# A change to a kernel

A Trainium2 kernel in Tile for eight cores. Each change is traced through the code before it is run; then its result is given, and at the end why.

## The reference

~~~python
import jax, jax.numpy as jnp
from jax import lax
import numpy as np
D_MODEL = 2048
BATCH = 1
SEQ = 256
DEPTH = 1
D_MIX = D_MODEL
D_FOX = D_MIX // 2
D_HGRN = D_MIX - D_FOX
FOX_HEADS = 8
FOX_HEAD_DIM = D_FOX // FOX_HEADS
HGRN_EXPAND = 128
HGRN_HEADS = D_HGRN // HGRN_EXPAND
HGRN_DV = D_HGRN // HGRN_HEADS
D_FF = 5632
CONV_WIDTH = 3
PLE_DIM = 256
Q_BLOCK = 128
CHUNK = 64
EPS = 1e-6
OFF_FOX_K = D_FOX
OFF_FOX_V = 2 * D_FOX
OFF_FOX_F = 3 * D_FOX
OFF_HG_Q = OFF_FOX_F + FOX_HEADS
OFF_HG_F = OFF_HG_Q + D_HGRN
OFF_HG_I = OFF_HG_F + D_HGRN
OFF_HG_G = OFF_HG_I + D_HGRN
N_IN = OFF_HG_G + D_HGRN
kernel_name = 'fox_hgrn2_parallel_hybrid_block'
def rms_norm(x, g):
    xf = x.astype(jnp.float32)
    y = xf * lax.rsqrt(jnp.mean(xf * xf, axis=-1, keepdims=True) + EPS)
    return (y * g.astype(jnp.float32)).astype(x.dtype)
def forgetting_attention(q, k, v, f_logit):
    b, s, h, dh = q.shape
    scale = dh ** -0.5
    c = jnp.cumsum(jax.nn.log_sigmoid(f_logit.astype(jnp.float32)), axis=1).transpose(0, 2, 1)
    qh = q.transpose(0, 2, 1, 3)
    kh = k.transpose(0, 2, 1, 3)
    vh = v.transpose(0, 2, 1, 3)
    outs = []
    for blk in range(s // Q_BLOCK):
        q0 = blk * Q_BLOCK
        q1 = q0 + Q_BLOCK
        logits = jnp.einsum('bhqd,bhkd->bhqk', qh[:, :, q0:q1], kh[:, :, :q1]).astype(jnp.float32) * scale
        logits = logits + c[:, :, q0:q1, None] - c[:, :, None, :q1]
        causal = (q0 + jnp.arange(Q_BLOCK))[:, None] >= jnp.arange(q1)[None, :]
        probs = jax.nn.softmax(jnp.where(causal, logits, -jnp.inf), axis=-1)
        outs.append(jnp.einsum('bhqk,bhkd->bhqd', probs.astype(v.dtype), vh[:, :, :q1]))
    o = jnp.concatenate(outs, axis=2)
    return o.transpose(0, 2, 1, 3).reshape(b, s, h * dh)
def hgrn2_recurrence(q, k, v, log_f):
    b, s, h, dk = q.shape
    dv = v.shape[-1]
    n = s // CHUNK
    def to_chunks(t):
        return t.astype(jnp.float32).reshape(b, n, CHUNK, h, t.shape[-1]).transpose(1, 0, 3, 2, 4)
    tri = jnp.arange(CHUNK)[:, None] >= jnp.arange(CHUNK)[None, :]
    def step(state, xs):
        qc, kc, vc, gc = xs
        cum = jnp.cumsum(gc, axis=2)
        o_inter = jnp.einsum('bhtk,bhkv->bhtv', qc * jnp.exp(cum), state)
        rel = jnp.where(tri[:, :, None], cum[:, :, :, None, :] - cum[:, :, None, :, :], -jnp.inf)
        scores = jnp.einsum('bhtk,bhsk,bhtsk->bhts', qc, kc, jnp.exp(rel))
        o_intra = jnp.einsum('bhts,bhsv->bhtv', scores, vc)
        last = cum[:, :, -1:, :]
        new_state = jnp.exp(last[:, :, 0, :])[..., None] * state + jnp.einsum('bhsk,bhsv->bhkv', kc * jnp.exp(last - cum), vc)
        return new_state, o_inter + o_intra
    state0 = jnp.zeros((b, h, dk, dv), jnp.float32)
    _, o = lax.scan(step, state0, (to_chunks(q), to_chunks(k), to_chunks(v), to_chunks(log_f)))
    return o.transpose(1, 0, 3, 2, 4).reshape(b, s, h, dv).astype(q.dtype)
def hgrn_lower_bounds(w_lb):
    cum = jnp.cumsum(jax.nn.softmax(w_lb.astype(jnp.float32), axis=0), axis=0)
    return cum - cum[0:1]
def token_mixer(h, w_in, b_f, lb, g_o, w_out):
    b, s, _ = h.shape
    z = h @ w_in
    fox_shape = (b, s, FOX_HEADS, FOX_HEAD_DIM)
    q_a = z[..., :OFF_FOX_K].reshape(fox_shape)
    k_a = z[..., OFF_FOX_K:OFF_FOX_V].reshape(fox_shape)
    v_a = z[..., OFF_FOX_V:OFF_FOX_F].reshape(fox_shape)
    f_a = z[..., OFF_FOX_F:OFF_HG_Q] + b_f
    y_fox = forgetting_attention(q_a, k_a, v_a, f_a)
    hg_shape = (b, s, HGRN_HEADS, HGRN_EXPAND)
    hv_shape = (b, s, HGRN_HEADS, HGRN_DV)
    q_b = z[..., OFF_HG_Q:OFF_HG_F]
    f_b = z[..., OFF_HG_F:OFF_HG_I].astype(jnp.float32)
    i_b = z[..., OFF_HG_I:OFF_HG_G]
    g_b = z[..., OFF_HG_G:]
    log_f = jnp.logaddexp(jnp.log(lb), jnp.log1p(-lb) + jax.nn.log_sigmoid(f_b))
    k_b = (1.0 - lb) * jax.nn.sigmoid(-f_b)
    o_b = hgrn2_recurrence(q_b.reshape(hg_shape), k_b.reshape(hg_shape), i_b.reshape(hv_shape), log_f.reshape(hg_shape))
    o_b = rms_norm(o_b, g_o) * jax.nn.silu(g_b.reshape(hv_shape))
    y = jnp.concatenate([y_fox, o_b.reshape(b, s, D_HGRN)], axis=-1)
    return y @ w_out
def conv_ffn(h, w_up, conv_w, conv_b, w_down):
    s = h.shape[1]
    u = h @ w_up
    u_pad = jnp.pad(u, ((0, 0), (CONV_WIDTH - 1, 0), (0, 0)))
    u = sum(conv_w[j] * u_pad[:, j:j + s] for j in range(CONV_WIDTH)) + conv_b
    gate, up = jnp.split(u, 2, axis=-1)
    return (jax.nn.silu(gate) * up) @ w_down
def setup_float32(seed: int = 0) -> dict:
    key = jax.random.key(0)
    ks = jax.random.split(key, 20)
    f32 = jnp.float32
    def nrm(k, shape, fan_in):
        return jax.random.normal(k, shape, f32) * fan_in ** -0.5
    def gain(k, shape):
        return 1.0 + 0.01 * jax.random.normal(k, shape, f32)
    return {
        'x': jax.random.normal(ks[0], (BATCH, SEQ, D_MODEL), f32),
        'p': jax.random.normal(ks[1], (DEPTH, BATCH, SEQ, PLE_DIM), f32),
        'g_mix_pre': gain(ks[2], (DEPTH, D_MODEL)),
        'w_in': nrm(ks[3], (DEPTH, D_MODEL, N_IN), D_MODEL),
        'b_fox_f': jax.random.uniform(ks[4], (DEPTH, FOX_HEADS), f32, minval=1.0, maxval=4.0),
        'w_hgrn_lb': 0.1 * jax.random.normal(ks[5], (DEPTH, D_HGRN), f32),
        'g_hgrn_out': gain(ks[6], (DEPTH, HGRN_DV)),
        'w_out': nrm(ks[7], (DEPTH, D_MIX, D_MODEL), D_MIX),
        'g_mix_post': gain(ks[8], (DEPTH, D_MODEL)),
        'g_ffn_pre': gain(ks[9], (DEPTH, D_MODEL)),
        'w_up': nrm(ks[10], (DEPTH, D_MODEL, 2 * D_FF), D_MODEL),
        'conv_w': nrm(ks[11], (DEPTH, CONV_WIDTH, 2 * D_FF), CONV_WIDTH),
        'conv_b': 0.01 * jax.random.normal(ks[12], (DEPTH, 2 * D_FF), f32),
        'w_down': nrm(ks[13], (DEPTH, D_FF, D_MODEL), D_FF),
        'g_ffn_post': gain(ks[14], (DEPTH, D_MODEL)),
        'g_ple_in': gain(ks[15], (DEPTH, D_MODEL)),
        'w_ple_gate': nrm(ks[16], (DEPTH, D_MODEL, D_MODEL), D_MODEL),
        'w_ple_proj': nrm(ks[17], (DEPTH, PLE_DIM, D_MODEL), PLE_DIM),
        'g_ple_post': gain(ks[18], (DEPTH, D_MODEL)),
    }
def reference_float32(x, p, g_mix_pre, w_in, b_fox_f, w_hgrn_lb, g_hgrn_out, w_out, g_mix_post,
              g_ffn_pre, w_up, conv_w, conv_b, w_down, g_ffn_post,
              g_ple_in, w_ple_gate, w_ple_proj, g_ple_post):
    lbs = hgrn_lower_bounds(w_hgrn_lb)
    h = x
    for i in range(DEPTH):
        mix = token_mixer(rms_norm(h, g_mix_pre[i]), w_in[i], b_fox_f[i], lbs[i], g_hgrn_out[i], w_out[i])
        h = h + rms_norm(mix, g_mix_post[i])
        ff = conv_ffn(rms_norm(h, g_ffn_pre[i]), w_up[i], conv_w[i], conv_b[i], w_down[i])
        h = h + rms_norm(ff, g_ffn_post[i])
        e = p[i] @ w_ple_proj[i]
        gate = jax.nn.sigmoid(rms_norm(h, g_ple_in[i]) @ w_ple_gate[i])
        h = h + rms_norm(e * gate, g_ple_post[i])
    return h
_drawn_inputs = setup_float32
def setup_float32(seed=0):
    import zlib
    import numpy as np
    out = dict(_drawn_inputs(seed))
    spreads = {}
    factors = {'g_mix_pre': 3.495,
     'g_hgrn_out': 34.377,
     'g_mix_post': 35.768,
     'g_ffn_pre': 40.4,
     'conv_b': 41.867,
     'g_ffn_post': 184.293,
     'g_ple_in': 175.018,
     'g_ple_post': 200.0}
    for name, (base, spread) in spreads.items():
        noise = np.random.default_rng([zlib.crc32(name.encode()), seed]).standard_normal(out[name].shape)
        drawn = base * np.exp(spread * noise) if base else spread * noise
        out[name] = __import__('jax').numpy.asarray(drawn.astype(out[name].dtype))
    for name, factor in factors.items():
        out[name] = (out[name] * factor).astype(out[name].dtype)
    return out
def setup_inputs():
    return {k: jnp.asarray(v).astype(jnp.bfloat16) for k, v in setup_float32(0).items()}
def reference(**inputs):
    out = reference_float32(**{k: v.astype(jnp.float32) for k, v in inputs.items()})
    return jax.tree.map(lambda v: v.astype(jnp.bfloat16), out)
~~~

## The kernel

This version passes the check below. Parts that the changes do not touch are left out, as marked.

~~~python
import numpy as np
import concourse.bass as bass
from concourse import mybir
from concourse.libnrt import PhysicalAddress, get_dma_mask_from_physical, logical_to_physical_core_id
ACTF = mybir.ActivationFunctionType
ALU = mybir.AluOpType
AX = mybir.AxisListType
BF = mybir.dt.bfloat16
HF = mybir.dt.float16
F32 = mybir.dt.float32
EPS = 1e-6
D = 2048
G8 = [list(range(8))]
HS = (64, 32, 16, 8, 4, 2, 1)
def input_shard_spec():
    a = ("core_a", "core_b", "hbm")
    c = ("hbm", "core_a", "core_b")
    return {
        "x": (None, None, "hbm"),
        "w_in": (None, "hbm", None),
        "g_mix_pre": (None, "hbm"),
        "w_out": (None, None, c),
        "w_down": (None, a, None),
        "w_ple_gate": (None, None, c),
        "w_ple_proj": (None, None, c),
        "g_mix_post": (None, c),
        "g_ffn_pre": (None, c),
        "g_ffn_post": (None, c),
        "g_ple_in": (None, c),
        "g_ple_post": (None, c),
    }
def _constants():
    t = np.arange(128)
    s = t[:, None]
    cols = [s > t]
    for h in HS:
        mid = t - t % (2 * h) + h - 1
        lower = (t % (2 * h)) < h
        cols.append(np.where(lower, (s > t) & (s <= mid), (s > mid) & (s <= t)))
    cols.append(s <= t)
    s32, t32 = np.arange(128)[:, None] % 32, np.arange(32)[None, :]
    for h in HS[2:]:
        same = (s32 // (2 * h)) == (t32 // (2 * h))
        cols.append(same & (s32 % (2 * h) < h) & (t32 % (2 * h) >= h))
    cols.append(s32 == t32)
    cols.append(np.where(s < t, -1e30, 0.0))
    return np.concatenate(cols, axis=1).astype(mybir.dt.np(BF))
def kernel(tc, ins, outs):
    nc = tc.nc
    pid = nc.sync.partition_id()
    E = mybir.EngineType
    with (
        tc.sbuf_pool(name="sb", bufs=1) as sb,
        tc.sbuf_pool(name="wk", bufs=2) as wk,
        tc.psum_pool(name="ps", bufs=1) as pp,
        tc.manual_schedule(engines={E.PE, E.Activation, E.DVE, E.Pool, E.SP}),
    ):
        _body(tc, nc, ins, outs, pid, sb, wk, pp)
def _body(tc, nc, ins, outs, pid, sb, wk, pp):
    act, vec, pool, pe, sp = nc.scalar, nc.vector, nc.gpsimd, nc.tensor, nc.sync
    share = {"fs00": "Yh0", "fs01": "Yf0", "fs10": "Yh1", "fs11": "Yf1", "fr00": "w_k", "fr01": "w_hg",
             "fr10": "w_v", "fr11": "x", "HP00": "w_hf", "HP01": "w_if", "HP10": "w_hq", "HP11": "w_q", "OT0": "EK", "OT1": "EQ", "HG": "EB",  "w_mx": "hT",
             "w_g": "w_o", "aT0": "prod", "uc0": "cst", "cb0": "snd0", "cb1": "snd1", "cb2": "snd2",
             "mg_m0": "r_hf", "mg_m1": "r_hq", "h_m0": "gg", "h_m1": "ge", "mg_f0": "r_k", "mg_f1": "r_hg",
             "h_f0": "r_v", "h_f1": "r_if", "t_z0": "gs", "t_z1": "ro", "u_z0": "r_q", "u_z1": "rB", "z0": "zt", "z1": "ab",
             "t_q": "t_hq", "t_k": "t_hq", "t_hg": "t_hq"}
    def S(name, shape, dt=BF):
        return sb.tile(shape, dt, name=name, tag=share.get(name, name))
    def W(name, shape, dt=BF):
        return wk.tile(shape, dt, name=name)
    def P(bank, name, shape, dt=F32):
        return pp.tile(shape, dt, name=name, tag=f"b{bank}")
    def mm(out, lhsT, rhs, start, stop):
        return pe.matmul(out, lhsT, rhs, start=start, stop=stop, skip_group_check=True)
    def after(inst, other):
        tc.add_manual_dep(inst.ins, other.ins.name,
                          mybir.DependencyInfo(mybir.DependencyClass.Sync, mybir.DependencyReason.DATA),
                          reason="placed by hand")
    slot_of = [(j % 4) * 2 + j // 4 for j in range(8)]
    epst = S("epst", [128, 1], F32)
    vec.memset(epst[:], EPS)
    def rsqrt(out, ssum, n):
        act.activation(out, ssum, ACTF.Ln, scale=1.0 / n, bias=epst[:])
        act.activation(out, out, ACTF.Exp, scale=-0.5)
    pair = pid // 2
    x = S("x", [128, 2, 1024])
    xsrc = ins["x"][0].rearrange("(a p) f -> p a f", p=128)
    for a in range(2):
        act.dma_start(out=x[:, a, :], in_=xsrc[:, a, :])
    act.preload_act_table_set("natural_log_exp_and_others")
    gv = S("gv", [13, 128])
    sp.dma_start(out=gv[0:8, :], in_=ins["g_mix_pre"][0].rearrange("(k f) -> k f", f=128))
    const = nc.inline_tensor(_constants(), name="mix_consts")
    cst = S("cst", list(const.shape))
# ... lines 95 to 97 left out
    c_cau = cst[:, 1344:1472]
    win = ins["w_in"][0].rearrange("(kt p) n -> p kt n", p=128)
    def load_in(name, off, gate=None, n=256):
        t = S(name, [128, 8, n])
        d = sp.dma_start(out=t[:, :, 0:256], in_=win[:, :, bass.ds(pair * 256 + off, 256)])
        if gate is not None:
            after(d, gate)
        return t
    w_hf = load_in("w_hf", 4104)
    w_hq = load_in("w_hq", 3080)
    mine = {e: e.partition_id() % 2 for e in (act, vec)}
    other = {e: (e.partition_id() + 1) % 2 for e in (act, vec)}
    ident = S("ident", [128, 128])
    pool.memset(ident[:], 1.0)
    pool.affine_select(ident[:], ident[:], pattern=[[1, 128]], base=0, channel_multiplier=-1,
                       compare_op=ALU.is_equal, fill=0.0)
    identf = S("identf", [128, 128], F32)
    pool.tensor_copy(identf[:], ident[:])
    identh = S("identh", [128, 128], HF)
    pool.tensor_copy(identh[:], ident[:])
    onec = S("onec", [128, 256])
# ... lines 119 to 122 left out
    def warm(bank, n):
        pw = P(bank, "pwarm", [128, 256])
        for _ in range(n):
            mm(pw[:], c_one, onec[:], True, True)
    AT = S("AT", [128, 2, 128], HF)
    pool.memset(AT[:], 0.0)
    Yh = [S(f"Yh{b}", [128, 8, 128], HF) for b in range(2)]
    Yf = [S(f"Yf{b}", [128, 8, 128], HF) for b in range(2)]
    STm = [S(f"STm{b}", [128, 8, 3], F32) for b in range(2)]
    H = [S(f"H{b}", [128, 8, 256], HF) for b in range(2)]
    fs = [[S(f"fs{b}{p}", [128, 8, 128]) for p in range(2)] for b in range(2)]
    def gather(cc, sem, dst, src):
        send(cc, sem, dst, src)()
    def send(cc, sem, dst, src):
        inc = cc.remote_dma_broadcast_einops(dst, src, remote_sem=sem, repeat="R p f -> S p R f")
        return lambda: cc.wait_inc(sem, inc, acquire=[dst])
    names = ("ss", "hf", "hq", "if", "q", "k", "hg", "v")
    width = {"ss": 2, "if": 258}
    recv = {n: S("r_" + n, [128, width.get(n, 256)], F32) for n in names}
    flat = [t[:] for t in Yh + Yf] + [STm[0][:], STm[1][:], H[0][:], H[1][:]] + [recv[n][:] for n in names]
    with tc.collective(replica_groups=G8, shared_outs=flat, sems=len(flat)) as cc:
        def sendbuf(n):
            w = width.get(n, 256)
            return sb.tile([128, w], F32, name="s_" + n, tag=f"snd{names.index(n) % 3}")
        def swap(n, src):
            sem = cc.sems[8 + names.index(n)]
            for arm in tc.SwitchCoreId([mybir.EngineType.Pool], n=128):
                dst = logical_to_physical_core_id(arm.logical ^ 1, arm.node_id_4, trn_type="TRN2")
                pa = PhysicalAddress.from_phys(dst)
                cc.remote_dma(recv[n][:], src[:], remote_sem=sem, pid=pa.pnc, routing_id=pa.rid,
                              dma_engine_mask=get_dma_mask_from_physical(arm.pa.phys, dst))
            cc.wait_inc(sem, 16, acquire=[recv[n][:]])
        ss = S("ss", [128, 2, 2], F32)
        s0 = S("s0", [128, 2], F32)
        rx = S("rx", [128, 2], F32)
        warm(5, 9)
        pg = P(6, "pg", [128, 8], BF)
        pe.transpose(pg[:], gv[0:8, :], ident[0:8, 0:8])
        gT = S("gT", [128, 8], F32)
        hT_ = S("hT", [128, 8, 256], HF)
        hT = [hT_[:, k, :] for k in range(8)]
        ptx = [P(g, f"ptx{g}", [128, 4, 128], BF) for g in range(4)]
        def evac(g):
            a, k0 = g // 2, 4 * (g % 2)
            o = hT_[:, k0 : k0 + 4, 128 * a : 128 * a + 128]
            if g != 1:
                vec.tensor_tensor(o, ptx[g][:], gT[:, k0 : k0 + 4].unsqueeze(2).to_broadcast([128, 4, 128]), ALU.mult)
            else:
                for k in range(4):
                    act.activation(o[:, k, :], ptx[g][:, k, :], ACTF.Copy, scale=gT[:, k0 + k : k0 + k + 1])
        for a in range(2):
            for kt in range(8):
                pe.transpose(ptx[2 * a + kt // 4][:, kt % 4, :], x[:, a, 128 * kt : 128 * kt + 128], ident[:])
        def square(a):
            ja = S(f"ja{a}", [128, 512])
            jv = S(f"jv{a}", [128, 512])
            act.activation(ja[:], x[:, a, 0:512], ACTF.Square, accum_out=ss[:, a, 0:1])
            return vec.scalar_tensor_tensor(jv[:], x[:, a, 512:1024], 1.0, x[:, a, 512:1024], ALU.mult, ALU.mult,
                                            accum_out=ss[:, a, 1:2])
        sq = square(0)
        vec.tensor_copy(gT[:], pg[:])
# ... lines 184 to 192 left out
        def tokmajor(bank, name, w, hook=None):
            ps = P(bank, name, [128, 2, 256])
            for b in range(2):
                if b and hook:
                    hook()
                for kt in range(8):
                    m = mm(ps[:, b, :], hT[kt][:, 128 * b : 128 * b + 128], w[:, kt, 0:256], b == 0 and kt == 0, kt == 7)
            return ps, m
        def featmajor(bank, name, w):
            ps = P(bank, name, [128, 2, 256])
            for h in range(2):
                for kt in range(8):
                    m = mm(ps[:, h, :], w[:, kt, 128 * h : 128 * h + 128], hT[kt], h == 0 and kt == 0, kt == 7)
            return ps, m
        def tok(ps, e, which, b=None):
            c = bass.ds(which[e] * 128, 128)
            return ps[:, :, c] if b is None else ps[:, b, c]
        def send_feat(n, ps):
            o = sendbuf(n)
            act.copy(o[:].unsqueeze(1), ps[:, bass.ds(other[act], 1), :])
            swap(n, o)
        def sum_feat(n, ps):
            t = S(f"t_{n}", [128, 256], F32)
            vec.tensor_tensor(t[:].unsqueeze(1), ps[:, bass.ds(mine[vec], 1), :], recv[n][:].unsqueeze(1), ALU.add)
            return t
# ... lines 218 to 268 left out
        zf = S("zf", [128, 2, 1], F32)
        vec.tensor_copy(s_if[:, 256:258].unsqueeze(2), pf[:, :, bass.ds(other[vec], 1)])
        vec.tensor_copy(zf[:], pf[:, :, bass.ds(mine[vec], 1)])
        act.activation(kk[:], zm[:], ACTF.Exp)
        qT = S("qT", [128, 2, 128], HF)
# ... lines 274 to 279 left out
        EB = S("EB", [128, 2, 8, 128], HF)
        for b in range(2):
            for c in range(2):
                pD = P(2 * b + c, f"pD{b}{c}", [128, 512])
                if b == 1 and c == 0:
                    mm(pD[:, 0:128], lf[:, b, :], c_pre, True, True)
                    mm(pD[:, 128:512], lf[:, b, :], c_seg[:, 128:512], True, True)
                else:
                    mm(pD[:], lf[:, b, :], c_seg[:, 512 * c : 512 * c + 512], True, True)
                act.activation(EB[:, b, 4 * c : 4 * c + 4, :].rearrange("p l t -> p (l t)"), pD[:], ACTF.Exp)
# ... lines 290 to 297 left out
        EK = S("EK", [128, 2, 8, 128], HF)
        EQ = S("EQ", [128, 2, 8, 128], HF)
        def products(e, b, c, which=(0, 1)):
            for dst, src, skip in [((EK, kT, 1), (EQ, qT, 0))[i] for i in which]:
                l0 = 1 if c == 0 and b == skip else 4 * c
                l1 = 4 * c + 4
                e.tensor_tensor(dst[:, b, l0:l1, :], EB[:, b, l0:l1, :],
                                src[:, b, :].unsqueeze(1).to_broadcast([128, l1 - l0, 128]), ALU.mult)
        ps_hg, m_hg = featmajor(4, "ps_hg", w_hg)
        send_feat("hg", ps_hg)
        products(vec, 0, 0)
        products(vec, 0, 1)
        fa = S("fa", [128, 2], F32)
        lff = S("lff", [128, 2], HF)
        zf_ = zf[:, :, 0]
        bfx = S("bfx", [128, 1], F32)
        vec.tensor_copy(bfx[:], bfox[:])
        vec.tensor_tensor(zf_, zf_, recv["if"][:, 256:258], ALU.add)
        for b in range(2):
            vec.tensor_scalar(zf[:, b, :], zf[:, b, :], rx[:, b : b + 1], bfx[:], ALU.mult, ALU.add)
        act.activation(fa[:], zf_, ACTF.Abs)
        act.activation(fa[:], fa[:], ACTF.Exp, scale=-1.0)
        act.activation(fa[:], fa[:], ACTF.Ln, bias=1.0)
        products(vec, 1, 0)
        products(vec, 1, 1)
        ps_k, m_k = featmajor(7, "ps_k", w_k)
        w_o = S("w_o", [128, 16, 256])
        osrc = ins["w_out"][0].rearrange("(kt p) n -> p kt n", p=128)
        def load_o(gate, q):
            d = sp.dma_start(out=w_o[:, 8 * q : 8 * q + 8, :], in_=osrc[:, 8 * q : 8 * q + 8, :])
            after(d, gate)
        load_o(m_hg, 0)
        load_o(m_k, 1)
        send_feat("k", ps_k)
        t_q = sum_feat("q", ps_q)
        fq = S("fq", [128, 256], HF)
        vec.scalar_tensor_tensor(fq[:], t_q[:], float(128 ** -0.5), rB[:], ALU.mult, ALU.mult)
        vec.tensor_scalar(zf_, zf_, 0.0, -1.0, ALU.min, ALU.mult)
        vec.tensor_tensor(lff[:], zf_, fa[:], ALU.add)
        iv = S("iv", [128, 2, 128], HF)
        r_i = recv["if"][:, 0:256].rearrange("p (b c) -> p b c", b=2)
        for b in range(2):
            vec.scalar_tensor_tensor(iv[:, b], tok(pz_if, vec, mine, b), rx[:, b : b + 1], r_i[:, b], ALU.mult, ALU.add)
# ... lines 341 to 346 left out
        for b in range(2):
            for g in range(4):
                sl = slice(32 * g, 32 * g + 32)
                mm(pAd[sl, b, 5, :], kT[:, b, sl], qT[:, b, sl], True, True)
                for l in range(5):
                    mm(pAd[sl, b, l, :], EK[:, b, 3 + l, sl], EQ[:, b, 3 + l, sl], True, True)
        pA = P(0, "pA", [128, 3, 128])
        for b in range(2):
# ... lines 355 to 360 left out
        vec.tensor_tensor(prod[:], pAd[:].rearrange("p b l t -> p b (l t)"),
                          c_msk.unsqueeze(1).to_broadcast([128, 2, 192]), ALU.mult)
        t_k = sum_feat("k", ps_k)
        vec.tensor_tensor(fk[:], t_k[:], rB[:], ALU.mult)
# ... lines 365 to 387 left out
        def hook():
            mm(pS[:, 0:128], fq[:, 0:128], fk[:, 0:128], False, True)
            mm(pS[:, 128:384], fq[:, 128:256], fk[:], False, True)
# ... lines 391 to 409 left out
        pO_ = pO[:].rearrange("p b t -> p (b t)")
        act.activation(osq[:], pO_, ACTF.Square)
        pR = P(1, "pR", [128, 256])
        mm(pR[:], c_one, osq[:], True, True)
# ... lines 414 to 428 left out
        PT = S("PT", [128, 3, 128], HF)
# ... lines 430 to 438 left out
        mm(pY[:, 1, :], vv[:, 1, :], PT[:, 2, :], False, True)
        yhg = S("yhg", [128, 256], HF)
        yfx = S("yfx", [128, 256], HF)
        y_hg = vec.tensor_tensor(yhg[:], gs[:], ro[:], ALU.mult)
        y_done = act.copy(yfx[:], pY[:].rearrange("p b t -> p (b t)"))
        for b in range(2):
            gather(cc, cc.sems[b], Yh[b][:], yhg[:, 128 * b : 128 * b + 128])
            gather(cc, cc.sems[2 + b], Yf[b][:], yfx[:, 128 * b : 128 * b + 128])
        warm(3, 14)
        def load(gate, out, in_):
            d = sp.dma_start(out=out, in_=in_)
            after(d, gate)
        w_u = S("w_u", [128, 16, 2, 704])
        usrc = ins["w_up"][0].rearrange("(kt p) n -> p kt n", p=128)
        def load_u(gate, c0, c1, q0, q1, n):
            for q in range(q0, q1):
                k, half = n * (q // 2), q % 2
                load(gate, w_u[:, k : k + n, half, c0:c1], usrc[:, k : k + n, bass.ds(pid * 704 + 5632 * half + c0, c1 - c0)])
        xo = S("xo", [128, 2, 256])
        gp = {n: S(n, [128, 256]) for n in ("g_mix_post", "g_ffn_post", "g_ple_post")}
        load(m_hg, xo[:], xsrc[:, :, bass.ds(pair * 256, 256)])
        load(m_hg, gp["g_mix_post"][:], ins["g_mix_post"][0:1, :].to_broadcast([128, 256]))
        cwr = S("cwr", [8, 704])
        pt = S("pt", [128, 2, 256])
        w_pr = S("w_pr", [128, 2, 256])
        for half in range(2):
            cols = bass.ds(pid * 704 + 5632 * half, 704)
            load(m_k, cwr[3 * half : 3 * half + 3, :], ins["conv_w"][0][:, cols])
            load(m_k, cwr[6 + half : 7 + half, :], ins["conv_b"][0:1, cols])
        load(m_k, pt[:], ins["p"][0, 0].rearrange("(a p) f -> p a f", p=128))
        load(m_k, w_pr[:], ins["w_ple_proj"][0].rearrange("(k p) n -> p k n", p=128))
        load_u(m_v, 0, 256, 0, 3, 4)
        load_u(y_done, 0, 256, 3, 5, 4)
        def stats(b, name, src, gpost, res):
            st = S(f"st_{name}{b}", [128, 3], F32)
            mg = S(f"mg_{name}{b}", [128, 256], F32)
            j1, j2, j3 = (W(f"j{i}", [128, 256]) for i in range(3))
            vec.tensor_tensor(mg[:], src, gpost, ALU.mult)
            act.activation(j1[:], src, ACTF.Square, accum_out=st[:, 0:1])
            vec.scalar_tensor_tensor(j2[:], mg[:], 2.0, res, ALU.mult, ALU.mult, accum_out=st[:, 1:2])
            m = act.activation(j3[:], mg[:], ACTF.Square, accum_out=st[:, 2:3])
            return st, mg, m
        def post_rstd(b, name, ST):
            rd = S(f"rd_{name}{b}", [128, 3], F32)
            r = S(f"r_{name}{b}", [128, 2], F32)
            vec.tensor_reduce(rd[:], ST[:].rearrange("p r f -> p f r"), AX.X, ALU.add)
            rsqrt(r[:, 0:1], rd[:, 0:1], D)
            return rd, r
        def pre_rstd(b, name, rd, r, ssq):
            q = S(f"q_{name}{b}", [128, 1], F32)
            vec.scalar_tensor_tensor(q[:], rd[:, 2:3], r[:, 0:1], rd[:, 1:2], ALU.mult, ALU.add)
            vec.scalar_tensor_tensor(q[:], q[:], r[:, 0:1], ssq, ALU.mult, ALU.add)
            rsqrt(r[:, 1:2], q[:], D)
            return q
        def residual(b, name, mg, r, res, dt=F32):
            h = S(f"h_{name}{b}", [128, 256], dt)
            vec.scalar_tensor_tensor(h[:], mg[:], r[:, 0:1], res, ALU.mult, ALU.add)
            return h
        def featurize(b, name, t, gpre, bank, dt, idn):
            pT = P(bank, f"pT_{name}{b}", [128, 2, 128], dt)
            o = S(f"o_{name}{b}", [128, 2, 128], dt)
            for m in range(2):
                pe.transpose(pT[:, m, :], t[:, 128 * m : 128 * m + 128], idn[:])
            d = vec.tensor_tensor(o[:], pT[:], gpre.unsqueeze(2).to_broadcast([128, 2, 128]), ALU.mult)
            return o, d, pT
        def project(b):
            pM = P(5 + b, f"pM{b}", [128, 256])
            for half, Y in ((1, Yh[b]), (0, Yf[b])):
                for k in range(8):
                    mm(pM[:], Y[:, k, :], w_o[:, 8 * half + k, :],
                       half == 1 and k == 0, half == 0 and k == 7)
            return pM
        def mix_norm(b, pT):
            o = S(f"o_m{b}", [128, 2, 128], HF)
            d = vec.tensor_tensor(o[:], pT[:], gT2[:, 0:2].unsqueeze(2).to_broadcast([128, 2, 128]), ALU.mult)
            return o, d
        def turn(b, bank, hn):
            pT = P(bank, f"pT_m{b}", [128, 2, 128], HF)
            for m in range(2):
                pe.transpose(pT[:, m, :], hn[:, 128 * m : 128 * m + 128], identh[:])
            return pT
        w_mx = S("w_mx", [128, 16, 128])
        ubank = ((0, 1, 2), (3, 4, 7))
        NS = (4, 4, 3)
        pU = [None, None]
        def up_banks(b):
            pU[b] = [P(ubank[b][i], f"pU{b}{i}", [128, 4, 128]) for i in range(3)]
        def up_mm(b, slot, kt):
            w = w_mx[:, kt, :] if slot == 10 else w_u[:, kt, slot % 2, 128 * (slot // 2) : 128 * (slot // 2) + 128]
            mm(pU[b][slot // 4][:, slot % 4, :], w, H[b][:, slot_of[kt // 2], 128 * (kt % 2) : 128 * (kt % 2) + 128],
               kt == 0 and slot % 4 == 0, kt == 15)
        def up(b, slots, k0, k1):
            for kt in range(k0, k1):
                for slot in slots:
                    up_mm(b, slot, kt)
        sq1 = S("sq1", [128, 1], F32)
        og = S("og", [128, 2, 128], HF)
        h1, q1 = [None] * 2, [None] * 2
        hn = [S(f"hn{b}", [128, 256], HF) for b in range(2)]
        pM0 = project(0)
        st0 = S("st_m0", [128, 3], F32)
        mg0 = S("mg_m0", [128, 256], F32)
        vec.tensor_tensor(mg0[:], pM0[:], gp["g_mix_post"][:], ALU.mult)
        j1, j2, j3 = (W(f"j{i}", [128, 256]) for i in range(3))
        act.activation(j1[:], pM0[:], ACTF.Square, accum_out=st0[:, 0:1])
        m0 = vec.scalar_tensor_tensor(j2[:], mg0[:], 2.0, xo[:, 0, :], ALU.mult, ALU.mult, accum_out=st0[:, 1:2])
        act.activation(j3[:], mg0[:], ACTF.Square, accum_out=st0[:, 2:3])
        gather(cc, cc.sems[4], STm[0][:], st0[:])
        load_u(m0, 0, 256, 5, 8, 4)
        pM1 = project(1)
        st1 = S("st_m1", [128, 3], F32)
        mg1 = S("mg_m1", [128, 256], F32)
        j1, j2, j3 = (W(f"j{i}", [128, 256]) for i in range(3))
        rd0, r0 = post_rstd(0, "m", STm[0])
        vec.tensor_tensor(mg1[:], pM1[:], gp["g_mix_post"][:], ALU.mult)
        act.activation(j1[:], pM1[:], ACTF.Square, accum_out=st1[:, 0:1])
        q1[0] = pre_rstd(0, "m", rd0, r0, s0[:, 0:1])
        h1[0] = residual(0, "m", mg0, r0, xo[:, 0, :])
        vec.scalar_tensor_tensor(j2[:], mg1[:], 2.0, xo[:, 1, :], ALU.mult, ALU.mult, accum_out=st1[:, 1:2])
        act.activation(j3[:], mg1[:], ACTF.Square, accum_out=st1[:, 2:3])
        vec.tensor_scalar(hn[0][:], h1[0][:], r0[:, 1:2], None, ALU.mult)
        wait_st1 = send(cc, cc.sems[5], STm[1][:], st1[:])
        pcw = P(3, "pcw", [128, 6, 8], BF)
        for j in range(5):
# ... lines 563 to 571 left out
        o, d0 = mix_norm(0, pTm0)
        wait_h0 = send(cc, cc.sems[6], H[0][:], o[:].rearrange("p m t -> p (m t)"))
        wait_st1()
        wait_h0()
# ... lines 576 to 588 left out
        h1[1] = residual(1, "m", mg1, r1, xo[:, 1, :])
        vec.tensor_scalar(hn[1][:], h1[1][:], r1[:, 1:2], None, ALU.mult)
        pTm1 = turn(1, 6, hn[1])
        o, d1 = mix_norm(1, pTm1)
        wait_h1 = send(cc, cc.sems[7], H[1][:], o[:].rearrange("p m t -> p (m t)"))
        wait_h1()
        load_u(d1, 256, 704, 4, 16, 2)
# ... lines 596 to 619 left out
        w_g = S("w_g", [128, 16, 256])
# ... lines 621 to 627 left out
    HP = [[S(f"HP{b}{m}", [128, 8, 128]) for m in range(2)] for b in range(2)]
    STz = [S(f"STz{b}", [128, 8, 1], F32) for b in range(2)]
    OT = [S(f"OT{b}", [128, 8, 256]) for b in range(2)]
    HG = S("HG", [128, 8, 256], HF)
    flat = [t[:] for u in (fr[0], fr[1], STf, HP[0], HP[1], STz, OT, [HG]) for t in u]
    with tc.collective(replica_groups=G8, shared_outs=flat, sems=17) as cc:
# ... lines 634 to 638 left out
        def conv_head(b, i, then=None):
            n = NS[i]
            lo = 4 * i
            uc = S(f"uc{len(cbs) % 2}", [128, 4, 128], HF)
            cb = S(f"cb{i}", [128, 4, 128], HF)
            c1 = S("c1", [128, 4, 128], HF)
            c0 = S("c0", [128, 4, 128], HF)
            cbs[b, i] = cb
            act.copy(uc[:, 0:n, :], pU[b][i][:, 0:n, :])
            if then:
                then()
            if b == 0:
                sl = slice(lo, lo + n)
                pool.tensor_copy(hal[:, sl, :], uc[:, 0:n, 126:128])
                pool.tensor_tensor(hc[:, sl, 0], hal[:, sl, 1], cw[:, sl, 1], ALU.mult)
                pool.tensor_tensor(hm[:, sl], hal[:, sl, 0], cw[:, sl, 0], ALU.mult)
                pool.tensor_tensor(hc[:, sl, 0], hc[:, sl, 0], hm[:, sl], ALU.add)
                pool.tensor_tensor(hc[:, sl, 1], hal[:, sl, 1], cw[:, sl, 0], ALU.mult)
            for s in range(n):
                w = cw[:, lo + s, :]
                if s % 2:
                    act.activation(cb[:, s, :], uc[:, s, :], ACTF.Identity, scale=w[:, 2:3], bias=w[:, 3:4])
                else:
                    vec.tensor_scalar(cb[:, s, :], uc[:, s, :], w[:, 2:3], w[:, 3:4], ALU.mult, ALU.add)
                if s % 2:
                    act.activation(c0[:, s, :], uc[:, s, :], ACTF.Copy, scale=w[:, 0:1])
                else:
                    vec.tensor_scalar(c0[:, s, :], uc[:, s, :], w[:, 0:1], None, ALU.mult)
            vec.tensor_tensor(c1[:, 0:n, :], uc[:, 0:n, :], cwh[:, lo : lo + n, :].to_broadcast([128, n, 128]), ALU.mult)
            vec.tensor_tensor(cb[:, 0:n, 1:128], cb[:, 0:n, 1:128], c1[:, 0:n, 0:127], ALU.add)
            vec.tensor_tensor(cb[:, 0:n, 2:128], cb[:, 0:n, 2:128], c0[:, 0:n, 0:126], ALU.add)
            if b == 1:
                vec.tensor_tensor(cb[:, 0:n, 0:2], cb[:, 0:n, 0:2], hc[:, lo : lo + n, :], ALU.add)
        def conv_tail(b, i):
            cb = cbs[b, i]
            sg = W("sg", [128, 2, 128], HF)
            act.activation(sg[:], cb[:, 0 : 3 : 2, :], ACTF.Silu)
            if i == 2:
                um = W("um", [64, 128], HF)
                vec.tensor_copy(um[:], cb[64:128, 2, :])
                vec.tensor_tensor(aT[b][:, 4, :], sg[:, 0, :], cb[:, 1, :], ALU.mult)
                vec.tensor_tensor(aT[b][0:64, 5, :], sg[0:64, 1, :], um[:], ALU.mult)
                vec.tensor_copy(aT[b][64:128, 5, :], aT[b][0:64, 5, :])
            else:
                vec.tensor_tensor(aT[b][:, 2 * i : 2 * i + 2, :], sg[:], cb[:, 1:4:2, :], ALU.mult)
        act.preload_act_table_set("silu_and_others")
# ... lines 685 to 704 left out
        def w_dc(c):
            return w_d[:].rearrange("p j (r q f) -> p j q r f", r=8, q=4)[:, :, c]
        def down(b, c):
            if c % 2 == 0:
                for e in (0, 1):
                    pds[b, c + e] = P(dbank[b][c + e], f"pd{b}{c + e}", [128, 8, 64])
                    sl = slice(64 * e, 64 * e + 64)
                    mm(pds[b, c + e][:].rearrange("p r f -> p (r f)"), aT[b][sl, 5, :], w_dc(c + e)[sl, 5], True, False)
            pd = pds[b, c]
            for j in range(5):
                mm(pd[:].rearrange("p r f -> p (r f)"), aT[b][:, j, :], w_dc(c)[:, j], False, j == 4)
            return pd
        def evacuate(b, c, pd, e):
            c2 = 64 * (c % 2)
            (act.copy if e is act else vec.tensor_copy)(
                fs[b][c // 2][:, :, c2 : c2 + 64].rearrange("p (k h) f -> p h k f", h=2),
                pd[:].rearrange("p (h k) f -> p h k f", h=2))
            if c % 2:
                p = c // 2
                sem = cc.sems[2 * b + p]
                inc = cc.remote_dma_broadcast_einops(fr[b][p][:], fs[b][p][:], remote_sem=sem,
                                                     rearrange="R P S F -> S P R F")
                cc.wait_inc(sem, inc, acquire=[fr[b][p][:]])
        mgf = [S(f"mg_f{b}", [128, 256], F32) for b in range(2)]
        stf = [S(f"st_f{b}", [128, 6], F32) for b in range(2)]
        of = [S(f"o_f{b}", [128, 2, 128]) for b in range(2)]
        def piece(b, m, bank):
            pF = P(bank, f"pF{b}{m}", [128, 128])
            for r in range(8):
                mm(pF[:], ident[:], fr[b][m][:, r, :], r == 0, r == 7)
            return pF
        def piece_stats(b, m, pF):
            cols = slice(128 * m, 128 * m + 128)
            j1, j2, j3 = (W(f"j{i}", [128, 256]) for i in range(3))
            mg, st = mgf[b][:, cols], stf[b]
            vec.tensor_tensor(mg, pF[:], gp["g_ffn_post"][:, cols], ALU.mult)
            act.activation(j1[:, 0:128], pF[:], ACTF.Square, accum_out=st[:, 3 * m : 3 * m + 1])
            vec.scalar_tensor_tensor(j2[:, 0:128], mg, 2.0, h1[b][:, cols], ALU.mult, ALU.mult,
                                     accum_out=st[:, 3 * m + 1 : 3 * m + 2])
            act.activation(j3[:, 0:128], mg, ACTF.Square, accum_out=st[:, 3 * m + 2 : 3 * m + 3])
        def stats_send(b):
            gather(cc, cc.sems[4 + b], STf[b][:], stf[b][:])
        def first_rstd(b):
            rd = S(f"rd_f{b}", [128, 3], F32)
            r = S(f"r_f{b}", [128, 2], F32)
            vec.tensor_reduce(rd[:], STf[b][:].rearrange("p r (q f) -> p f (r q)", f=3), AX.X, ALU.add)
            rsqrt(r[:, 0:1], rd[:, 0:1], D)
            return rd, r
        def piece_turn(b, m, t, bank, dt, idn):
            pT = P(bank, f"pT_f{b}{m}", [128, 128], dt)
            pe.transpose(pT[:], t[:, 128 * m : 128 * m + 128], idn[:])
            return pT
        def piece_send(b, m, pT):
            vec.tensor_scalar(of[b][:, m, :], pT[:], gT2[:, 2 + m : 3 + m], None, ALU.mult)
            gather(cc, cc.sems[((6, 16), (7, 13))[b][m]], HP[b][m][:], of[b][:, m, :])
        def piece_mm(pG, b, m, k0=0, k1=8):
            for k in range(k0, k1):
                mm(pG[:], HP[b][m][:, slot_of[k], :], w_g[:, 2 * k + m, :], m == 0 and k == 0, m == 1 and k == 7)
        def ple_mm(pG, X, k0=0, k1=16):
            for kt in range(k0, k1):
                mm(pG[:], X[:, slot_of[kt // 2], 128 * (kt % 2) : 128 * (kt % 2) + 128], w_g[:, kt, :], kt == 0, kt == 15)
        def gated(b, t):
            z = S(f"z{b}", [128, 256], F32)
            jz = W("j0", [128, 256])
            st = S(f"st_z{b}", [128, 1], F32)
            vec.tensor_tensor(z[:], t[:], eh[:, b, :], ALU.mult)
            vec.scalar_tensor_tensor(jz[:], z[:], 1.0, z[:], ALU.mult, ALU.mult, accum_out=st[:])
            gather(cc, cc.sems[8 + b], STz[b][:], st[:])
            return z
        def gain(z):
            vec.tensor_tensor(z[:], z[:], gp["g_ple_post"][:], ALU.mult)
        def final_rstd(b):
            rd = S(f"rd_z{b}", [128, 1], F32)
            r = S(f"r_z{b}", [128, 1], F32)
            vec.tensor_reduce(rd[:], STz[b][:].rearrange("p r f -> p f r"), AX.X, ALU.add)
            rsqrt(r[:], rd[:], D)
            return r
        def finish(b, z, r, h2):
            ot = S(f"ot{b}", [128, 256])
            vec.scalar_tensor_tensor(ot[:], z[:], r, h2[:], ALU.mult, ALU.add)
            n = 64 if b else 128
            for t in range(128 // n):
                sl = slice(n * t, n * t + n)
                gather(cc, cc.sems[10 + 4 * t * b + b], OT[b][sl], ot[sl])
                for h in range(2):
                    (act if b and h else sp).dma_start(out=outs[0][0][128 * b + n * t : 128 * b + n * t + n, 1024 * h : 1024 * h + 1024].rearrange("t (k f) -> t k f", k=4),
                                 in_=OT[b][sl, h : 8 : 2, :])
        gather(cc, cc.sems[12], HG[:], og[:].rearrange("p m t -> p (m t)"))
        conv_head(1, 1)
        conv_tail(1, 1)
        pdA = [down(0, c) for c in range(4)]
        conv_head(1, 2)
        evacuate(0, 0, pdA[0], act)
        conv_tail(1, 2)
        evacuate(0, 1, pdA[1], act)
        evacuate(0, 2, pdA[2], vec)
# ... lines 801 to 805 left out
        for m in range(2):
            piece_stats(0, m, pF[m])
        stats_send(0)
        pdB += [down(1, 1)]
        evacuate(1, 1, pdB[1], act)
        pdB += [down(1, 2)]
        rdA, rA = first_rstd(0)
        hbA = residual(0, "fb", mgf[0], rA, h1[0][:], BF)
        pT = [piece_turn(0, m, hbA, (2, 5)[m], BF, ident) for m in range(2)]
        for m in range(2):
            piece_send(0, m, pT[m])
        pre_rstd(0, "f", rdA, rA, q1[0][:])
        h2A = residual(0, "f", mgf[0], rA, h1[0][:])
        evacuate(1, 2, pdB[2], vec)
        pdB += [down(1, 3)]
        evacuate(1, 3, pdB[3], act)
        act.preload_act_table_set("sigmoid_and_others")
        pGA = P(7, "pG0", [128, 256])
        pF1a = piece(1, 0, 3)
        piece_stats(1, 0, pF1a)
        piece_mm(pGA, 0, 0, 0, 4)
        pTa = piece_turn(1, 0, mgf[1], 4, F32, identf)
        piece_send(1, 0, pTa)
        piece_mm(pGA, 0, 0, 4, 8)
        piece_mm(pGA, 0, 1)
        pF1b = piece(1, 1, 0)
        piece_stats(1, 1, pF1b)
        pTb = piece_turn(1, 1, mgf[1], 2, F32, identf)
        stats_send(1)
        piece_send(1, 1, pTb)
        tA = S("t_z0", [128, 256], F32)
        act.activation(tA[:], pGA[:], ACTF.Sigmoid, scale=rA[:, 1:2])
        act.preload_act_table_set("natural_log_exp_and_others")
        zA = gated(0, tA)
        pGh = P(5, "pGh", [128, 256])
        ple_mm(pGh, HG)
        pGB = P(6, "pG1", [128, 256])
        piece_mm(pGB, 1, 0)
        piece_mm(pGB, 1, 1)
        rdB, rB_ = first_rstd(1)
        qr = S("qr", [128, 2], F32)
        rr = S("rr", [128, 2], F32)
        vec.tensor_reduce(qr[:, 1:2], STz[0][:].rearrange("p r f -> p f r"), AX.X, ALU.add)
# ... lines 849 to 855 left out
        finish(0, zA, rr[:, 1:2], h2A)
        h2B = residual(1, "f", mgf[1], rB_, h1[1][:])
        tB = S("t_z1", [128, 256], F32)
        vec.scalar_tensor_tensor(tB[:], pGB[:], rB_[:, 0:1], Gh[:], ALU.mult, ALU.add)
# ... lines 860 to 865 left out
~~~

## The check

Each version is built for the chip and then run in the instruction-level simulator with its race detector on. The run must end, and the outputs must be finite and agree with the reference within bounds. A version can fail by a data race, a semaphore race, a deadlock, NaN or inf, wrong values, a read of memory that it has not written, or a refusal by the build. The simulator fills memory that was never written with NaN and refuses most reads of bytes that still belong to an earlier tile. Tile gives a tile its slot at its first write; tiles of one tag take their slots in the order in which the code first writes them, while other ready work may be reordered; a deadlock over slots is found when the kernel is built. The race detector takes semaphore waits and drains, with what follows from them, as order. Queue order serves between TensorE's matmuls and transposes, except in the row-tile case below; on another engine it does not order a compute instruction's write after an earlier compute instruction's read, whatever the distance. It also counts as data races, when nothing orders them, two engines on one PSUM bank and 32-partition quadrant, reads included; two matmuls from different row tiles of one tiling mode into one bank and quadrant; and two Pool instructions in which different Q7 cores both read or both write the same 16 partitions, the cores being counted from each operand's start partition. A wait on an engine's compute instruction covers its earlier compute instructions. Most reads of SBUF or PSUM bytes last written under another tensor's name are refused, padding included.

## Change 1, to the kernel above

~~~diff
--- before.py
+++ after.py
@@ -14,20 +14,19 @@
 HS = (64, 32, 16, 8, 4, 2, 1)
 def input_shard_spec():
     a = ("core_a", "core_b", "hbm")
-    c = ("hbm", "core_a", "core_b")
     return {
         "x": (None, None, "hbm"),
         "w_in": (None, "hbm", None),
         "g_mix_pre": (None, "hbm"),
-        "w_out": (None, None, c),
+        "w_out": (None, None, a),
         "w_down": (None, a, None),
-        "w_ple_gate": (None, None, c),
-        "w_ple_proj": (None, None, c),
-        "g_mix_post": (None, c),
-        "g_ffn_pre": (None, c),
-        "g_ffn_post": (None, c),
-        "g_ple_in": (None, c),
-        "g_ple_post": (None, c),
+        "w_ple_gate": (None, None, a),
+        "w_ple_proj": (None, None, a),
+        "g_mix_post": (None, a),
+        "g_ffn_pre": (None, a),
+        "g_ffn_post": (None, a),
+        "g_ple_in": (None, a),
+        "g_ple_post": (None, a),
     }
 def _constants():
     t = np.arange(128)
@@ -76,7 +75,6 @@
         tc.add_manual_dep(inst.ins, other.ins.name,
                           mybir.DependencyInfo(mybir.DependencyClass.Sync, mybir.DependencyReason.DATA),
                           reason="placed by hand")
-    slot_of = [(j % 4) * 2 + j // 4 for j in range(8)]
     epst = S("epst", [128, 1], F32)
     vec.memset(epst[:], EPS)
     def rsqrt(out, ssum, n):
@@ -106,6 +104,7 @@
     w_hf = load_in("w_hf", 4104)
     w_hq = load_in("w_hq", 3080)
     mine = {e: e.partition_id() % 2 for e in (act, vec)}
+    from_partner = (vec.partition_id() % 2 + vec.partition_id() // 4) % 2
     other = {e: (e.partition_id() + 1) % 2 for e in (act, vec)}
     ident = S("ident", [128, 128])
     pool.memset(ident[:], 1.0)
@@ -137,9 +136,10 @@
         inc = cc.remote_dma_broadcast_einops(dst, src, remote_sem=sem, repeat="R p f -> S p R f")
         return lambda: cc.wait_inc(sem, inc, acquire=[dst])
     names = ("ss", "hf", "hq", "if", "q", "k", "hg", "v")
+    xc = S("xc", [128, 2, 2, 256])
     width = {"ss": 2, "if": 258}
     recv = {n: S("r_" + n, [128, width.get(n, 256)], F32) for n in names}
-    flat = [t[:] for t in Yh + Yf] + [STm[0][:], STm[1][:], H[0][:], H[1][:]] + [recv[n][:] for n in names]
+    flat = [t[:] for t in Yh + Yf] + [STm[0][:], STm[1][:], H[0][:], H[1][:]] + [recv[n][:] for n in names] + [xc[:, 1]]
     with tc.collective(replica_groups=G8, shared_outs=flat, sems=len(flat)) as cc:
         def sendbuf(n):
             w = width.get(n, 256)
@@ -152,6 +152,16 @@
                 cc.remote_dma(recv[n][:], src[:], remote_sem=sem, pid=pa.pnc, routing_id=pa.rid,
                               dma_engine_mask=get_dma_mask_from_physical(arm.pa.phys, dst))
             cc.wait_inc(sem, 16, acquire=[recv[n][:]])
+        def swap_x(sem):
+            for arm in tc.SwitchCoreId([mybir.EngineType.Pool], n=128):
+                rank = arm.logical % 8
+                dst = logical_to_physical_core_id(arm.logical ^ 1, arm.node_id_4, trn_type="TRN2")
+                pa = PhysicalAddress.from_phys(dst)
+                c = 256 * ((rank ^ 1) % 4)
+                for h in range(2):
+                    cc.remote_dma(xc[:, 1, h], x[:, h, c : c + 256], remote_sem=sem, pid=pa.pnc, routing_id=pa.rid,
+                                  dma_engine_mask=get_dma_mask_from_physical(arm.pa.phys, dst))
+            cc.wait_inc(sem, 32, acquire=[xc[:, 1]])
         ss = S("ss", [128, 2, 2], F32)
         s0 = S("s0", [128, 2], F32)
         rx = S("rx", [128, 2], F32)
@@ -305,6 +315,7 @@
                                 src[:, b, :].unsqueeze(1).to_broadcast([128, l1 - l0, 128]), ALU.mult)
         ps_hg, m_hg = featmajor(4, "ps_hg", w_hg)
         send_feat("hg", ps_hg)
+        swap_x(cc.sems[16])
         products(vec, 0, 0)
         products(vec, 0, 1)
         fa = S("fa", [128, 2], F32)
@@ -323,6 +334,8 @@
         ps_k, m_k = featmajor(7, "ps_k", w_k)
         w_o = S("w_o", [128, 16, 256])
         osrc = ins["w_out"][0].rearrange("(kt p) n -> p kt n", p=128)
+        d = sp.dma_start(out=xc[:, 0], in_=xsrc[:, :, bass.ds((pid % 4) * 256, 256)])
+        after(d, m_hg)
         def load_o(gate, q):
             d = sp.dma_start(out=w_o[:, 8 * q : 8 * q + 8, :], in_=osrc[:, 8 * q : 8 * q + 8, :])
             after(d, gate)
@@ -445,6 +458,8 @@
             gather(cc, cc.sems[b], Yh[b][:], yhg[:, 128 * b : 128 * b + 128])
             gather(cc, cc.sems[2 + b], Yf[b][:], yfx[:, 128 * b : 128 * b + 128])
         warm(3, 14)
+        xo = S("xo", [128, 2, 256])
+        vec.tensor_copy(xo[:].unsqueeze(1), xc[:, bass.ds(from_partner, 1)])
         def load(gate, out, in_):
             d = sp.dma_start(out=out, in_=in_)
             after(d, gate)
@@ -454,9 +469,7 @@
             for q in range(q0, q1):
                 k, half = n * (q // 2), q % 2
                 load(gate, w_u[:, k : k + n, half, c0:c1], usrc[:, k : k + n, bass.ds(pid * 704 + 5632 * half + c0, c1 - c0)])
-        xo = S("xo", [128, 2, 256])
         gp = {n: S(n, [128, 256]) for n in ("g_mix_post", "g_ffn_post", "g_ple_post")}
-        load(m_hg, xo[:], xsrc[:, :, bass.ds(pair * 256, 256)])
         load(m_hg, gp["g_mix_post"][:], ins["g_mix_post"][0:1, :].to_broadcast([128, 256]))
         cwr = S("cwr", [8, 704])
         pt = S("pt", [128, 2, 256])
@@ -525,7 +538,7 @@
             pU[b] = [P(ubank[b][i], f"pU{b}{i}", [128, 4, 128]) for i in range(3)]
         def up_mm(b, slot, kt):
             w = w_mx[:, kt, :] if slot == 10 else w_u[:, kt, slot % 2, 128 * (slot // 2) : 128 * (slot // 2) + 128]
-            mm(pU[b][slot // 4][:, slot % 4, :], w, H[b][:, slot_of[kt // 2], 128 * (kt % 2) : 128 * (kt % 2) + 128],
+            mm(pU[b][slot // 4][:, slot % 4, :], w, H[b][:, kt // 2, 128 * (kt % 2) : 128 * (kt % 2) + 128],
                kt == 0 and slot % 4 == 0, kt == 15)
         def up(b, slots, k0, k1):
             for kt in range(k0, k1):
@@ -717,8 +730,7 @@
         def evacuate(b, c, pd, e):
             c2 = 64 * (c % 2)
             (act.copy if e is act else vec.tensor_copy)(
-                fs[b][c // 2][:, :, c2 : c2 + 64].rearrange("p (k h) f -> p h k f", h=2),
-                pd[:].rearrange("p (h k) f -> p h k f", h=2))
+                fs[b][c // 2][:, :, c2 : c2 + 64], pd[:])
             if c % 2:
                 p = c // 2
                 sem = cc.sems[2 * b + p]
@@ -759,10 +771,10 @@
             gather(cc, cc.sems[((6, 16), (7, 13))[b][m]], HP[b][m][:], of[b][:, m, :])
         def piece_mm(pG, b, m, k0=0, k1=8):
             for k in range(k0, k1):
-                mm(pG[:], HP[b][m][:, slot_of[k], :], w_g[:, 2 * k + m, :], m == 0 and k == 0, m == 1 and k == 7)
+                mm(pG[:], HP[b][m][:, k, :], w_g[:, 2 * k + m, :], m == 0 and k == 0, m == 1 and k == 7)
         def ple_mm(pG, X, k0=0, k1=16):
             for kt in range(k0, k1):
-                mm(pG[:], X[:, slot_of[kt // 2], 128 * (kt % 2) : 128 * (kt % 2) + 128], w_g[:, kt, :], kt == 0, kt == 15)
+                mm(pG[:], X[:, kt // 2, 128 * (kt % 2) : 128 * (kt % 2) + 128], w_g[:, kt, :], kt == 0, kt == 15)
         def gated(b, t):
             z = S(f"z{b}", [128, 256], F32)
             jz = W("j0", [128, 256])
@@ -786,9 +798,8 @@
             for t in range(128 // n):
                 sl = slice(n * t, n * t + n)
                 gather(cc, cc.sems[10 + 4 * t * b + b], OT[b][sl], ot[sl])
-                for h in range(2):
-                    (act if b and h else sp).dma_start(out=outs[0][0][128 * b + n * t : 128 * b + n * t + n, 1024 * h : 1024 * h + 1024].rearrange("t (k f) -> t k f", k=4),
-                                 in_=OT[b][sl, h : 8 : 2, :])
+                sp.dma_start(out=outs[0][0][128 * b + n * t : 128 * b + n * t + n, :],
+                             in_=OT[b][sl].rearrange("p k f -> p (k f)"))
         gather(cc, cc.sems[12], HG[:], og[:].rearrange("p m t -> p (m t)"))
         conv_head(1, 1)
         conv_tail(1, 1)
@@ -827,15 +838,21 @@
         pTa = piece_turn(1, 0, mgf[1], 4, F32, identf)
         piece_send(1, 0, pTa)
         piece_mm(pGA, 0, 0, 4, 8)
-        piece_mm(pGA, 0, 1)
+        piece_mm(pGA, 0, 1, 0, 3)
         pF1b = piece(1, 1, 0)
-        piece_stats(1, 1, pF1b)
-        pTb = piece_turn(1, 1, mgf[1], 2, F32, identf)
-        stats_send(1)
-        piece_send(1, 1, pTb)
+        piece_mm(pGA, 0, 1, 3, 8)
+        mg, j4 = mgf[1][:, 128:256], W("j2", [128, 256])
+        vec.tensor_tensor(mg, pF1b[:], gp["g_ffn_post"][:, 128:256], ALU.mult)
+        j1 = W("j1", [128, 256])
+        act.activation(j1[:, 0:128], pF1b[:], ACTF.Square, accum_out=stf[1][:, 3:4])
         tA = S("t_z0", [128, 256], F32)
         act.activation(tA[:], pGA[:], ACTF.Sigmoid, scale=rA[:, 1:2])
         act.preload_act_table_set("natural_log_exp_and_others")
+        pTb = piece_turn(1, 1, mgf[1], 2, F32, identf)
+        for i, (c, f) in enumerate(((h1[1][:, 128:256], 2.0), (mg, 1.0))):
+            vec.scalar_tensor_tensor(j4[:, 0:128], mg, f, c, ALU.mult, ALU.mult, accum_out=stf[1][:, 4 + i : 5 + i])
+        stats_send(1)
+        piece_send(1, 1, pTb)
         zA = gated(0, tA)
         pGh = P(5, "pGh", [128, 256])
         ple_mm(pGh, HG)
~~~

### Trace

1. Hunks in order.
   - Shard spec: w_out, w_ple_gate, w_ple_proj and five gain vectors go from order c to order a.
   - `slot_of` is removed.
   - `from_partner` is added on the Vector queue.
   - New tile `xc` [128,2,2,256] bf16; `xc[:, 1]` joins `flat`, so one more semaphore.
   - `swap_x` is defined, and called with `cc.sems[16]` after `send_feat("hg")`.
   - An SP load into `xc[:, 0]` is placed before `load_o`.
   - `xo` is now a Vector copy from `xc`; its old load is gone.
   - `up_mm`, `piece_mm`, `ple_mm` index by plain block number.
   - `evacuate` copies without permuting.
   - `finish` issues one SP store per slice instead of two stores.
   - The tail splits `piece_mm(pGA, 0, 1)` and unrolls `piece_stats(1, 1)` around the sigmoid (banks 7, 0, 2; tags j1, j2).

2. Column ownership. The old `slot_of[j] = (j % 4) * 2 + j // 4` gives 0,2,4,6,1,3,5,7, so block j lay on core 2*(j%4)+j//4. With order c, hbm is the major axis, so pid = 4*core_a + 2*core_b + hbm. With order a, block j lies on core j. Does every consumer follow?
   - w_up: H slot r now holds features 256r..256r+255. `H[b][:, kt // 2, ...]` pairs kt=0,1 with slot 0, kt=7 with slot 3 and kt=15 with slot 7, matching w_up's unpermuted rows.
   - w_ple_gate: `HP[b][m][:, k, :]` goes with `w_g[:, 2 * k + m, :]`, rows 256k+128m. `HG` follows the same rule.
   - The w_down sum: `w_dc(c)` has r = column block and 64 columns of quarter c. `pd` [128,8,64] goes to `fs[b][c // 2][:, :, c2 : c2 + 64]`, so slot r holds block r and is sent to core r, its owner under a.
   - Output: `OT[b][sl].rearrange("p k f -> p (k f)")` puts slot k at columns 256k. Shapes are [n,2048] on both sides, n=128 or 64.
   - `project` uses w_out rows by head, which the column order does not touch.

   The permutation goes away consistently in the printed lines. Whether a left-out line still names `slot_of` is not visible.

3. The residual source. x is sharded by hbm only, so a core holds columns 1024*(pid%2) onward, while core pid needs block pid: half pid//4, local block pid%4. If pid//4 == pid%2 the block is local, otherwise it is the partner's.
   - pid 0: halves 0 and 0, `from_partner` = 0.
   - pid 1: own half 1, needed 0, `(1+0)%2` = 1.
   - pid 4: own half 0, needed 1, value 1.
   - pid 7: own 1, needed 1, `(1+1)%2` = 0.

   The local load `bass.ds((pid % 4) * 256, 256)` ends at 1024 at most. For the partner route, rank 0 sends to 1 with `c = 256 * ((0 ^ 1) % 4)` = 256, which is block 1 of half 0, what core 1 needs. Rank 5 sends to 4 with c = 0: half 1, block 0, global block 4. Rank 6 sends to 7 with c = 768. All agree.

4. Who writes `xc` before `vec.tensor_copy(xo[:].unsqueeze(1), xc[:, bass.ds(from_partner, 1)])`? `xc[:, 0]` comes from SP; `xc[:, 1, 0]` and `xc[:, 1, 1]` come from two remote writes. `cc.wait_inc(sem, 32, acquire=[xc[:, 1]])` counts two increments of 16, as the one-transfer `swap` waits 16. The Trainium skill's DMA page warns that transfers sharing a semaphore can fill an intermediate count; here only the full sum of both is awaited, so neither half can be missing. Both writers are traced accesses of `xc`, and the copy follows both in code, so Tile gives it waits on SP and Pool. Shapes match at [128,1,2,256]. The SP write covers bytes 0 to 1023 and the remote one 1024 to 2047, so they do not overlap.

5. Semaphore index: `flat` was 4+2+2+8 = 16, now 17, so `cc.sems[16]` exists. Printed uses are 0 to 7 and 8 to 15; 16 is used once in this collective.

6. Is `x` still raw and alive at `swap_x`? Printed readers are transposes and squares; the norm scale goes in later through `rx` and `rB`. The next owner of tag x is `fr11`, a shared output of the second collective, first written later in code. Its slot must wait for the swap's reads, since release depends on all accessors. Lines 184 to 192 are left out, and any write to `x` there is unseen.

7. Deadlock around the swap? Both partners run it at the same Pool position, after the hg exchange, and each sends before it waits. The SP load waits for `m_hg`, a matmul earlier in code. `xo` is read first in `m0`'s products, after the copy. No cycle.

8. Space: `xc` adds 2048 bytes per partition; `xo` is only moved. The total cannot be formed from the printed lines.

9. Tail, matmuls. `piece_mm(pGA, 0, 1, 0, 3)` runs k = 0,1,2; `piece` writes bank 0; then k = 3..7, stop at k = 7. Does the bank 0 start disturb pGA? The PSUM page limits clearing to the bank written; pGA is in bank 7. No trip is lost or repeated.

10. Tail, statistics. Old m = 1 columns: 3 holds pF squared, 4 holds 2*mg*h1, 5 holds mg squared. New: Square goes to `stf[1][:, 3:4]`. Loop i=0 has c = h1, f = 2.0, target 4:5; i=1 has c = mg, f = 1.0, target 5:6. Both are in place before `stats_send(1)`. Vector and Scalar both read pF1b in bank 0, which would be a conflict if unordered; Tile serializes any same-bank pair of two engines within a tensor. `mg` and `h1` are SBUF fp32, so the Vector operands are legal.

11. Tags: `j4` is tag j2, first written by the loop, reused by i=1 on the same queue under Tile's WAW tracking. `j1` is tag j1, written by Scalar; its older slot holder was Scalar's too, released through Tile. Each tag still has one live new tile against bufs=2. pTb in bank 2 and pGh in bank 5 keep their order per tag. Could moving the sends behind the sigmoid make a cycle? The sigmoid needs pGA, which needs HP[0][0..1], gathered earlier on Pool; pTb needs only `mg` from Vector. None needs STf[1] or HP[1][1].

12. Tables: Square and Sigmoid still precede the preload of the natural-log set; mg's square moved to Vector. `finish` on SP: the b=1 stores follow the `gather` wait for OT, and stored rows are disjoint.

13. Weighing: the riskiest access is the Vector read of `xc[:, from_partner]`, closed by the 32-count wait and the tracked SP load. What remains is 2 KiB of space and unseen lines. No fault is found on any schedule, and the forecast is that the version passes.

Verdict before the run: it passes the check (chance of passing: 83 in 100).

### Result

The version passed the check.

## Why change 1 passed

A near version gave wrong values:

~~~text
AssertionError: relative error 1.054804e+00 > 2e-2
assert 1.0548042308120769 < 0.02
~~~

From that version to this one:

~~~diff
--- before.py
+++ after.py
@@ -731,6 +731,5 @@
             c2 = 64 * (c % 2)
             (act.copy if e is act else vec.tensor_copy)(
-                fs[b][c // 2][:, :, c2 : c2 + 64].rearrange("p (k h) f -> p h k f", h=2),
-                pd[:].rearrange("p (h k) f -> p h k f", h=2))
+                fs[b][c // 2][:, :, c2 : c2 + 64], pd[:])
             if c % 2:
                 p = c // 2
~~~

The easiest place to break is the column exchange in `evacuate`. The shard spec now gives `g_ffn_post`, and the seven other operands that had order c, the order `("core_a", "core_b", "hbm")`, so core j owns column block j. `rearrange="R P S F -> S P R F"` sends slot S of `fs` to core S, so slot S must hold block S. `fs[b][c // 2][:, :, c2 : c2 + 64], pd[:]` keeps that.

The near version kept `"p (k h) f -> p h k f"` against `"p (h k) f -> p h k f"`: slot 2k+h received block 4h+k. Slots 0 to 7 then held blocks 0, 4, 1, 5, 2, 6, 3, 7, so six of the eight cores summed another core's columns. Core 1, for example, scaled block 4 by the gains of block 1 and added it to its own residual block 1.

Nothing is unwritten and nothing is unordered, so the run ends finite and only the comparison catches it: `relative error 1.054804e+00 > 2e-2`. Those two lines are the whole difference from the passing version. In the original kernel the same permutation was right, because order c put block j on core 2*(j%4)+j//4. The deciding rule comes from the code: the slot a block is sent in must be its owner under the shard spec.

On a chip. No chip run of this version is shown, and a pass in the simulator leaves that open.

The trace in hindsight. The forecast was right. Step 2 decided it: it derives ownership under both orders and finds that "slot r holds block r and is sent to core r", exactly what the near version broke; recounted, it stands.

Step 4 is false in "Tile gives it waits on SP and Pool": `cc.wait_inc` executes nothing on Pool by default, and the copy itself waits for the count of 32. Step 7 is false in "each sends before it waits" for the same reason: no engine waits at that point. Its conclusion, no cycle, stands.

Step 3's "All agree" overreaches for rank 6 to 7: that transfer carries global block 3, while core 7 needs block 7. It is harmless, since `from_partner` is 0 there.

The result settles the doubts over space, unseen uses of `slot_of` and unseen writes to `x`.

To carry over. When a change reorders which core owns which column block, recompute for every exchange that scatters by slot which block each slot holds and which core receives it; a permutation left over from the old order fails only in the values.
